# A change to a kernel

A Trainium2 kernel in raw Bass. Each change is traced through the code before it is run; then its result is given, and at the end why.

## The inputs

From the reference program:

~~~python
D_MODEL = 1024
BATCH = 1
SEQ = 512
DEPTH = 2
N_MIXERS = 2
EPS = 1e-6
A_EXPAND = 2
A_WIDTH = A_EXPAND * D_MODEL
A_CHUNK = 128
A_HEADS = 16
A_HEAD_DIM = A_WIDTH // A_HEADS
B_GROUPS = ((128, 1), (512, 4), (2048, 16))
B_N_GROUPS = len(B_GROUPS)
B_HEADS = 16
B_HEAD_DIM = 64
B_WIDTH = B_HEADS * B_HEAD_DIM
B_QKV = B_N_GROUPS * 3 * B_WIDTH
B_TOTAL_HEADS = B_N_GROUPS * B_HEADS
REL_BUCKETS = 32
REL_EXACT = 8
REL_MAX_DISTANCE = 1024
N_A_LAYERS = (DEPTH + 1) // 2
N_B_LAYERS = DEPTH // 2
NEG_INF = -1e30
N_MEM = 256
N_A_LAYERS_2 = DEPTH // 2
N_B_LAYERS_2 = DEPTH - N_A_LAYERS_2
QBLOCK = 128
TOK_HEADS = 12
HEAD_DIM = 64
MEM_HEADS = 4
MEM_HEAD_DIM = 64
TOK_WIDTH = TOK_HEADS * HEAD_DIM
MEM_WIDTH = MEM_HEADS * MEM_HEAD_DIM
MIX_WIDTH = TOK_WIDTH + MEM_WIDTH
MLA_Q_RANK = 256
MLA_KV_RANK = 128
MLA_NOPE = 64
MLA_ROPE = 32
MLA_V = HEAD_DIM
ROPE_THETA = 10000.0
MLA_IN = MLA_Q_RANK + MLA_KV_RANK + MLA_ROPE + MEM_WIDTH
NSA_GROUPS = 2
NSA_BRANCHES = 3
def setup_inputs(seed=0):
    out = dict(first_inputs(seed))
    for name, value in second_inputs(seed + 1).items():
        if name != "x":
            out[name + "_2"] = value
    return out
def setup_inputs(seed=0):
    import zlib
    import numpy as np
    out = dict(_drawn_inputs(seed))
    spreads = {}
    factors = {'mla_q_norm_g_2': 8.0,
     'mla_kv_norm_g_2': 8.0,
     'cmp_pos_2': 5.051,
     'cmp_b1_2': 28.338,
     'mem_2': 2.824,
     'w_mem_kv_2': 2.788}
    for name, (base, spread) in spreads.items():
        noise = np.random.default_rng([zlib.crc32(name.encode()), seed]).standard_normal(out[name].shape)
        drawn = base * np.exp(spread * noise) if base else spread * noise
        out[name] = __import__('jax').numpy.asarray(drawn.astype(out[name].dtype))
    for name, factor in factors.items():
        out[name] = (out[name] * factor).astype(out[name].dtype)
    return out
~~~

## The kernel

This version passes the check below. Parts that the changes do not touch are left out, as marked.

~~~python
import math
from contextlib import ExitStack
import numpy as np
import concourse.bass as bass
from concourse import mybir
F32 = mybir.dt.float32
F32R = mybir.dt.float32r
ALU = mybir.AluOpType
ACT = mybir.ActivationFunctionType
AX = mybir.AxisListType
P = 128
SEQ, D = 512, 1024
TT = SEQ // P
KD = D // P
# ... lines 15 to 22 left out
N_MEM = 256
HEADS = 12
MLA_QR, MLA_KVR, MLA_NOPE, MLA_ROPE = 256, 128, 64, 32
# ... lines 26 to 45 left out
class Counts:
    def __init__(self, known):
        self.known, self.total, self.value = known, {}, {}
    def step(self, name, *labels, by=1):
        self.total[name] = self.total.get(name, 0) + by
        for label in labels or (None,):
            self.value[name, label] = self.total[name]
        return by
# ... lines 54 to 60 stand in the diff
    cmp_pt_copied cmp_scored cmp_shifted cmp_weighted dve_step exp_done
    g_read gains_loaded gate_read group_diffs group_exps group_weights
    h1_zeroed half_ready head_turned heads_turned hidden_high hidden_split
    hot_loaded ident_loaded kv_copied kv_kept kvf_read masked
    maxed mem_high mem_kv_back mem_kv_copied mem_kv_stored mem_loaded
    mem_split mem_turned mix_const0 mix_ready mix_split ngates_read
    nq_read nsa_const o0_permuted o1_weighted o_read p_turned
# ... lines 68 to 78 left out
    panels, ids = [], {}
# ... lines 80 to 95 left out
    for part, c in (("u", 0), ("u", 1), ("g", 0), ("g", 1), ("u", 2), ("g", 2), ("u", 3), ("g", 3)):
# ... lines 97 to 100 left out
        for hf in range(2):
# ... lines 102 to 144 left out
        for kk in range(2):
# ... lines 146 to 154 left out
def build(nc, A, out, scratch, ctx, counts):
    step, at = counts.step, counts.at
    sem = {name: ctx.enter_context(nc.semaphore(name)) for name in SIGNALS.split()}
    panels, ids, widths = weight_panels(A)
    base = [(nc.sbuf_base + 63) // 64 * 64]
    def at_off(name, shape, off, dt=F32):
        return nc.alloc_sbuf_tensor_at(name, shape, dt, offset=off)
    def place(nbytes):
        base[0] += nbytes
        return base[0] - nbytes
    KB = 1024
    ident = at_off("ident", [P, P], place(512))
# ... lines 167 to 169 left out
    XTH = at_off("xt_high", [P, KD, SEQ], xt0, F32R)
    XTL = at_off("xt_low", [P, KD, SEQ], xt0 + 16 * KB, F32R)
    gb0 = place(8 * KB)
    GB = [at_off(f"gain{i}", [P, D], gb0 + 4 * KB * i) for i in range(2)]
    r0 = place(8 * KB)
    R = [at_off(f"row{i}", [P, D], r0 + 4 * KB * i) for i in range(2)]
    G = at_off("gate_rows", [P, 4, 512], r0)
    raw0 = place(16 * KB)
    RAW = [at_off(f"raw{i}", [P, 2048], raw0 + 8 * KB * i) for i in range(2)]
    w0 = place(32 * KB)
    WH = [at_off(f"w_high{i}", [P, 2048], w0 + 8 * KB * i, F32R) for i in range(2)]
    WL = [at_off(f"w_low{i}", [P, 2048], w0 + 16 * KB + 8 * KB * i, F32R) for i in range(2)]
# ... lines 182 to 187 stand in the diff
    HTL = at_off("hidden_low", [P, KF, SEQ], rg + 44 * KB, F32R)
    ps = [ctx.enter_context(nc.psum_tensor(f"bank{i}", [P, 512], F32)) for i in range(8)]
# ... lines 190 to 197 left out
    BS = at_off("b_s_all", [P, 2048], r0)
    MTH = at_off("mem_high", [P, KD, N_MEM], rg + 32 * KB, F32R)
    MTL = at_off("mem_low", [P, KD, N_MEM], rg + 40 * KB, F32R)
    KVS = at_off("mem_kv_out", [P, 2, 4, N_MEM], rg + 48 * KB)
    MEM = at_off("mem_rows", [P, 2, D], rg + 56 * KB)
# ... lines 203 to 215 stand in the diff
    bS = at_off("b_norm", [P, TT, 16], rg + 80 * KB + 2304)
# ... lines 217 to 224 stand in the diff
    ZR = at_off("mla_c", [P, TT, 416], r0)
# ... lines 226 to 285 left out
    SS = small[:, 0:16]
# ... lines 287 to 299 left out
    def task(scores, view, scale, bias, heads, turns, values, finish, width):
        return dict(scores=scores, view=view, scale=scale, bias=bias, heads=heads, turns=turns,
                    values=values, finish=finish, width=width)
    def heads_of(rows, t, h0, n):
        return rows[:, t, :].rearrange("p (h d) -> p h d", d=64)[:, h0:h0 + 2 * n - 1:2, :]
    def keys_reversed(w, h0, n, lo, hi):
# ... lines 306 to 311 stand in the diff
                for j in range(4):
                    sc, hd, tn, va = [], [], [], []
                    for e in range(2):
                        h = 4 * (j // 2) + 2 * e + j % 2
                        s = 64 * (j % 2)
                        sc.append((e * 256 + lo, e * 256 + hi, bQT[s:s + 64, h // 2, P * b:P * b + P],
# ... lines 318 to 347 left out
    def row_task(out, q, k, scale, bias, W, v, pair, o, t, gate=None, first=True, last=True):
        n = len(out)
        s = n % 8
        tk = task([(0, W, q, k)], lambda t, W=W: t[:, 0:W], scale, bias,
                  [(0, W, NM[:, s:s + 1], DS[:, s:s + 1])],
                  [(P * w, P) for w in range(W // P)],
                  [v(w) for w in range(W // P)], gate, (NM[:, s:s + 1], 1, 0))
        tk.update(bank=6 + pair % 2, rows=slice(o, o + 64), cols=slice(P * t, P * t + P), first=first, last=last,
                  pair=pair, opens=o == 0 and t == 0 and first, closes=o == 64 and t == TT - 1 and last)
# ... lines 357 to 365 left out
    def mla_tasks():
        out = []
        for j in range(HEADS // 2):
            for t in range(TT):
                for h in (2 * j, 2 * j + 1):
                    W = P * (t + 1)
# ... lines 372 to 375 left out
    def nsa_tasks():
        out = []
        for i in range(HEADS // 2):
            for t in range(TT):
                for br in range(2):
                    for g in range(2):
                        W = P * (t + 1)
# ... lines 383 to 387 left out
    ATT = {}
    for g in range(3):
        for hf in range(2):
# ... lines 391 to 398 left out
        sp.dma_start(ident[:], A["ident"]).then_inc(sem["ident_loaded"], step("ident_loaded", by=16))
# ... lines 400 to 407 left out
                sp.wait_ge(sem["w_low_ready"], at("w_low_ready", g - 2))
# ... lines 409 to 420 left out
    def _(pe):
        def mm3(o, lh, ll, rh, rl, start, stop):
            pe.matmul(o, lh, rh, start=start, stop=False, skip_group_check=True)
            pe.matmul(o, lh, rl, start=False, stop=False, skip_group_check=True)
            return pe.matmul(o, ll, rh, start=False, stop=stop, skip_group_check=True)
        def early_half(name, jobs, s, panel_done=True):
            g = ids[name][0]
            pe.wait_ge(sem["w_low_ready"], at("w_low_ready", g))
# ... lines 429 to 439 left out
                ins.then_inc(sem["product_done"], step("product_done", ("panel", g)))
        def product(name, nk, jobs, free, after_rows=None, between=None):
            gs = ids[name]
            for i, g in enumerate(gs):
                if between and i == 1:
                    between()
                if after_rows and i == 0:
                    early_half(name, jobs, after_rows)
                    continue
                pe.wait_ge(sem["w_low_ready"], at("w_low_ready", g))
                for j, (o, operands) in enumerate(jobs):
                    if i == 0:
                        free(j)
                    for kk in range(nk):
                        ins = mm3(o, *operands(kk, i * nk + kk, WH[g % 2], WL[g % 2]),
                                  i == 0 and kk == 0, i == len(gs) - 1 and kk == nk - 1)
                    last = i == len(gs) - 1
                    labels = ([("acc", name, j)] if last else []) + ([("panel", g)] if j == len(jobs) - 1 else [])
                    if labels:
                        ins.then_inc(sem["product_done"], step("product_done", *labels))
        def feature(w, c, xh, xl, n=SEQ):
            def operands(kk, k, wh, wl):
                a = kk * w + c
                return wh[:, a:a + P], wl[:, a:a + P], xh[:, k, 0:n], xl[:, k, 0:n]
            return operands
        def token(w, c, n, tokens, xh, xl):
            def operands(kk, k, wh, wl):
                a = kk * w + c
                return xh[:, k, tokens], xl[:, k, tokens], wh[:, a:a + n], wl[:, a:a + n]
            return operands
        def down(name, kt, hh, hl, ready, free, s):
# ... lines 471 to 480 left out
                pe.wait_ge(sem["w_low_ready"], at("w_low_ready", g))
# ... lines 482 to 485 left out
                ins.then_inc(sem["product_done"], step("product_done", ("panel", g)))
            for t in range(TT):
# ... lines 488 to 492 left out
                        pe.wait_ge(sem["w_low_ready"], at("w_low_ready", g))
# ... lines 494 to 496 left out
                labels = [("acc", name, t)]
                if t == TT - 1:
                    labels += [("panel", gs[-2]), ("panel", gs[-1])]
                ins.then_inc(sem["product_done"], step("product_done", *labels))
            for t in (TT - 2, TT - 1):
                turn_row(s, t)
        def turn_row(s, t):
# ... lines 504 to 508 left out
            for k in range(KD):
# ... lines 510 to 557 stand in the diff
            for u in range(N // 2 + 3):
                if u < N // 2:
                    a, b = 2 * u, 2 * u + 1
                    if u >= 2:
                        pe.wait_ge(sem["masked"], at("masked", (name, b - 4)))
                    for n in (a, b):
                        (lo, hi, q, k), = tasks[n]["scores"]
                        pe.matmul(ps[n % 4][:, lo:hi], q, k, start=True,
                                  stop=True).then_inc(sem["scored"], step("scored", (name, n)))
                if 2 <= u < N // 2 + 2:
                    for m in (2 * u - 4, 2 * u - 3):
                        pe.wait_ge(sem["p_scaled"], at("p_scaled", (name, m)))
                        if m >= 2:
                            pe.wait_ge(sem["pt_copied"], at("pt_copied", (name, m - 2)))
                        for i, (c, w) in enumerate(tasks[m]["turns"]):
                            ins = pe.transpose(ps[4 + m % 2][0:w, i * P:(i + 1) * P], SBs[m % 6][:, c:c + w], ident[:])
                        ins.then_inc(sem["p_turned"], step("p_turned", (name, m)))
                if u >= 3:
                    a, b = 2 * u - 6, 2 * u - 5
                    pe.wait_ge(sem["pt_copied"], at("pt_copied", (name, b)))
                    if tasks[a]["opens"] and tasks[a]["pair"] >= 2:
                        pe.wait_ge(sem["pair_split"], at("pair_split", (name, tasks[a]["pair"] - 2)))
                    parts = len(tasks[a]["values"])
                    for i in range(parts):
                        for m in (a, b):
                            tk = tasks[m]
                            ins = pe.matmul(ps[tk["bank"]][tk["rows"], tk["cols"]], tk["values"][i],
                                            PTs[m % 4][:, i * P:(i + 1) * P],
# ... lines 586 to 594 stand in the diff
                pe.wait_ge(sem["mix_ready"], at("mix_ready", (name, t)))
                for k in range(KD):
                    ins = pe.transpose(ps[2 * t + k // 4][:, (k % 4) * P:(k % 4 + 1) * P],
                                       src[:, t, k * P:(k + 1) * P], ident[:])
                ins.then_inc(sem["turned"], step("turned", (name, t)))
        def bias_rows():
# ... lines 601 to 606 left out
            ins.then_inc(sem["bias_multiplied"], step("bias_multiplied"))
# ... lines 608 to 632 left out
        setA, setB = (0, 1, 2, 3), (4, 5, 6, 7)
# ... lines 634 to 641 left out
                pe.wait_ge(sem["bias_copied"], at("bias_copied"))
# ... lines 643 to 668 left out
        for c in range(4):
            if c >= 2:
                product(("u", c), 4, [(ps[setB[j]][:], feature(512, j * P, XTH, XTL)) for j in range(4)],
                        lambda j, c=c: pe.wait_ge(sem["spatial_read"], at("spatial_read", 12 + j)) if c == 2 else pe.wait_ge(sem["u_read"], at("u_read", (c - 1, j))))
            product(("g", c), 4, [(ps[setA[j]][:], feature(512, j * P, XTH, XTL)) for j in range(4)],
                    lambda j, c=c: pe.wait_ge(sem["spatial_read"], at("spatial_read", 8 + j)) if c == 0 else pe.wait_ge(sem["g_read"], at("g_read", (c - 1, j))))
        def gmlp_free():
# ... lines 676 to 709 stand in the diff
            f = (l, i)
            for c in range(5):
                product(("gate", l, i, c), 4, [(ps[setA[j]][:], feature(512, j * P, XTH, XTL)) for j in range(4)],
# ... lines 713 to 720 left out
            def free():
                pe.wait_ge(sem["up_read"], at("up_read", (f, 5, 1)))
            down(("down", l, i), KF, HTH, HTL,
                 lambda k: pe.wait_ge(sem["hidden_split"], at("hidden_split", (f, k // 4))) if k % 4 == 0 else None, free, then)
# ... lines 725 to 744 left out
                    def operands(kk, k, wh, wl):
                        return (CTH[:, 2, tile(t)], CTL[:, 2, tile(t)], wh[:, n * 512:n * 512 + 512],
                                wl[:, n * 512:n * 512 + 512])
# ... lines 748 to 778 left out
                pe.wait_ge(sem["w_low_ready"], at("w_low_ready", g))
# ... lines 780 to 791 left out
                ins.then_inc(sem["product_done"], step("product_done", *labels))
# ... lines 793 to 858 left out
    def _(act):
        done = [0]
        def prepare(g):
            while done[0] <= min(g, len(panels) - 1):
                n = done[0]
                act.wait_ge(sem[f"panel_loaded{n % 2}"], at(f"panel_loaded{n % 2}", n))
                if n >= 2:
                    act.wait_ge(sem["product_done"], at("product_done", ("panel", n - 2)))
                w = widths[n]
                act.activation(WH[n % 2][:, 0:w], RAW[n % 2][:, 0:w], ACT.Copy).then_inc(sem["w_high_ready"], step("w_high_ready", n))
                done[0] += 1
        def after(name, j, labels_only=False):
            if j == 0:
                prepare(ids[name][-1] + 1)
            act.wait_ge(sem["product_done"], at("product_done", ("acc", name, j)))
        def split_turned(s, t, hh, perm=False):
            act.wait_ge(sem["turned"], at("turned", (s, t)))
            for b in range(2):
                dst = hh[:, 4 * b:4 * b + 4, t:SEQ:4] if perm else hh[:, 4 * b:4 * b + 4, t * P:(t + 1) * P]
                ins = act.activation(dst, ps[2 * t + b][:].rearrange("p (k n) -> p k n", k=4), ACT.Copy)
            ins.then_inc(sem["turned_high"], step("turned_high", (s, t)))
        def rows(s, y=None):
# ... lines 881 to 883 left out
            for t in range(TT + 1):
                if t < TT:
                    if kind in ("post", "post_pre"):
                        act.wait_ge(sem["product_done"], at("product_done", ("acc", y, t)))
# ... lines 888 to 891 left out
                        for half in range(2):
                            ins = act.activation(R[t % 2][:, 512 * half:512 * half + 512], ps[2 * t + half][:], ACT.Square,
                                                 accum_out=SS[:, 4 * t + half:4 * t + half + 1])
# ... lines 895 to 902 left out
                    if kind in ("pre", "post_pre"):
                        act.activation(R[t % 2][:], X[:, t, :], ACT.Square,
                                              accum_out=SS[:, 4 * t + 2:4 * t + 3]).then_inc(sem["squared_x"], step("squared_x", (s, t)))
                if y and t == TT - 1:
                    act.wait_ge(sem["product_done"], at("product_done", ("acc", y, t)))
                    prepare(ids[y][-1] + 1)
                if t >= 1 and s != "l12":
# ... lines 910 to 933 stand in the diff
            HH = MIX[name][0]
            for n in range(N + 8):
                if n < N:
                    act.wait_ge(sem["masked"], at("masked", (name, n)))
                    for a, b, m, d in tasks[n]["heads"]:
                        ins = act.activation(SBs[n % 6][:, a:b], SBs[n % 6][:, a:b], ACT.Exp, bias=m, scale=-1.0,
                                             accum_out=d)
                    ins.then_inc(sem["exp_done"], step("exp_done", (name, n)))
                if 4 <= n < N + 4:
                    m = n - 4
                    act.wait_ge(sem["p_turned"], at("p_turned", (name, m)))
                    if m >= 4:
                        act.wait_ge(sem["weighted"], at("weighted", (name, m - 4)))
                    w = P * len(tasks[m]["turns"])
                    act.activation(PTs[m % 4][:, 0:w], ps[4 + m % 2][:, 0:w], ACT.Copy).then_inc(sem["pt_copied"], step("pt_copied", (name, m)))
# ... lines 949 to 954 left out
                        act.wait_ge(sem["weighted"], at("weighted", (name, n - 8)))
# ... lines 956 to 984 left out
        def g_part(c):
# ... lines 986 to 992 left out
            for j in range(4):
                h = 4 * c + j
                act.wait_ge(sem["y_multiplied"], at("y_multiplied", h))
                act.activation(YH[:, h, :], U[:, c % 2, j, :], ACT.Copy).then_inc(sem["y_high_ready"], step("y_high_ready", h))
# ... lines 997 to 1005 left out
        rows("s1", "a_out")
        act.wait_ge(sem["xt_ready"], at("xt_ready", ("s1", TT - 1)))
        act.wait_ge(sem["rows_done"], at("rows_done", ("s1", TT - 1)))
        for src, dst, a in ((XTH, XWH, SEQ - 64), (XTH, XWH, 0), (XTL, XWL, SEQ - 64), (XTL, XWL, 0)):
# ... lines 1010 to 1037 stand in the diff
            f = (l, i)
            for c in range(6):
                gname = ("gate", l, i, c) if c < 5 else ("last", l, i)
                ng = 4 if c < 5 else 2
                for j in range(ng):
                    after(gname, j)
                    if c:
                        act.wait_ge(sem["hidden_split"], at("hidden_split", (f, c - 1)))
                    act.activation(G[:, j, :], ps[j][:], ACT.Silu).then_inc(sem["gate_read"], step("gate_read", (f, c, j)))
# ... lines 1047 to 1057 left out
        for t in range(TT):
# ... lines 1059 to 1062 left out
            act.activation(mPT[0][:, 0:256], ZR[:, t, 0:256], ACT.Square,
                                  accum_out=SS[:, t:t + 1]).then_inc(sem["c_read"], step("c_read", t))
# ... lines 1065 to 1102 left out
        ins = act.activation(VV[:, :, 0, :], ps[3][:].rearrange("p (t n) -> p t n", t=TT), ACT.Copy)
# ... lines 1104 to 1158 left out
    def _(dve):
        done = [0]
        chain = [0]
        def prepare(g):
            while done[0] <= min(g, len(panels) - 1):
                n = done[0]
                w = widths[n]
                dve.wait_ge(sem["w_high_ready"], at("w_high_ready", n))
                dve.tensor_tensor(WL[n % 2][:, 0:w], RAW[n % 2][:, 0:w], WH[n % 2][:, 0:w].bitcast(F32),
                                         ALU.subtract).then_inc(sem["w_low_ready"], step("w_low_ready", n))
                done[0] += 1
# ... lines 1170 to 1173 left out
        def after(name, j):
            if j == 0:
                prepare(ids[name][-1] + 1)
            dve.wait_ge(sem["product_done"], at("product_done", ("acc", name, j)))
# ... lines 1178 to 1184 left out
        def rows(s, y=None):
# ... lines 1186 to 1188 left out
            for t in range(TT + 1):
# ... lines 1190 to 1194 left out
                        dve.wait_ge(sem["product_done"], at("product_done", ("acc", y, t)))
# ... lines 1196 to 1227 left out
                                                        in1=GB[0 if kind == "pre" else 1][:], op0=ALU.mult, op1=ALU.mult).then_inc(sem["rows_done"], step("rows_done", (s, t)))
                if y and t == TT - 1:
# ... lines 1230 to 1264 stand in the diff
            HH, HL = MIX[name]
            for n in range(N + 9):
                if n < N:
                    tk = tasks[n]
                    m_ap = tk["width"][0]
                    sb, sc = tk["view"](SBs[n % 6]), tk["view"](ps[n % 4])
                    if name == "nsa" and n < 96 and n % 16 == 0:
                        i = n // 16
                        if i >= 2:
                            dve.wait_ge(sem["masked"], at("masked", (name, 16 * (i - 1) - 1)))
# ... lines 1275 to 1280 left out
                        dve.wait_ge(sem["p_turned"], at("p_turned", (name, n - 6)))
                    dve.wait_ge(sem["scored"], at("scored", (name, n)))
                    if tk["bias"] is not None:
                        ins = dve.tensor_tensor_reduce(sb, sc, tk["bias"], -tk["scale"], BIG, ALU.add, ALU.min, m_ap)
                    else:
                        ins = dve.tensor_scalar(sb, sc, -tk["scale"], BIG, ALU.mult, ALU.min, accum_out=m_ap)
                    ins.then_inc(sem["masked"], step("masked", (name, n)))
                if 2 <= n < N + 2:
                    m = n - 2
                    tk = tasks[m]
                    rd = RD[:, m % 8:m % 8 + 1]
                    dve.wait_ge(sem["exp_done"], at("exp_done", (name, m)))
# ... lines 1293 to 1300 left out
                    dve.wait_ge(sem["weighted"], at("weighted", (name, n - 8)))
                    dve.tensor_tensor(nOC[:, j, :], ps[tasks[n - 8]["bank"]][:], nOC[:, j, :],
                                      ALU.add).then_inc(sem["pair_summed"], step("pair_summed", j))
# ... lines 1304 to 1322 left out
                dve.wait_ge(sem["bias_multiplied"], at("bias_multiplied"))
                dve.tensor_copy(BROW[0:16, 0:384], ps[4][0:16, 0:384])
                dve.tensor_copy(BROW[0:16, 384:896], ps[5][0:16, :]).then_inc(sem["bias_copied"], step("bias_copied"))
# ... lines 1326 to 1331 left out
        dve.wait_ge(sem["bias_stored"], at("bias_stored"))
# ... lines 1333 to 1356 left out
        dve.wait_ge(sem["b_s_loaded"], at("b_s_loaded"))
        dve.wait_ge(sem["mem_kv_stored"], at("mem_kv_stored"))
        for h in range(A_HEADS):
            dve.wait_ge(sem["spatial_done"], at("spatial_done", h))
            bias = BS[:, h * P:h * P + P].rearrange("p (c n) -> p c n", c=1).to_broadcast([P, TT, P])
# ... lines 1362 to 1381 left out
        y_part(2)
# ... lines 1383 to 1398 stand in the diff
        link(dve.tensor_tensor(bS[:], bS[:], bD[:, 2], ALU.add))
        link(dve.reciprocal(bS[:], bS[:]))
# ... lines 1401 to 1424 stand in the diff
            ins.then_inc(sem["mix_ready"], step("mix_ready", ("b", t)))
# ... lines 1426 to 1438 left out
                    dve.wait_ge(sem["product_done"], at("product_done", ("acc", uname, j if c < 5 else j + 2)))
# ... lines 1440 to 1531 left out
        dve.wait_ge(sem["product_done"], at("product_done", ("acc", "nsa_gates", 0)))
# ... lines 1533 to 1543 left out
        def keep(t):
            dve.wait_ge(sem["cmp_weighted"], at("cmp_weighted", t))
            cols = slice(t * P, t * P + P)
            dve.tensor_copy(nOC[:, 0:4, cols], ps[4][:].rearrange("p (j n) -> p j n", j=4))
            dve.tensor_copy(nOC[:, 4:6, cols], ps[5][:, 0:256].rearrange("p (j n) -> p j n", j=2)).then_inc(sem["cmp_o_read"], step("cmp_o_read", t))
# ... lines 1549 to 1573 left out
        def load(dst, src, name, label=None):
# ... lines 1575 to 1609 left out
        pool.wait_ge(sem["bias_copied"], at("bias_copied"))
        for g in range(3):
            load(scratch[f"bias{g}"], BROW[0:16, BIAS_AT[g]:BIAS_AT[g] + BIAS_W[g]], "bias_stored")
        pool.wait_ge(sem["bias_stored"], at("bias_stored"))
# ... lines 1614 to 1632 left out
                    pool.wait_ge(sem["masked"], at("masked", (prev, len(ATT[prev][0]) - 1)))
# ... lines 1634 to 1636 left out
                pool.wait_ge(sem["bias_loaded"], at("bias_loaded", (g, hf)))
                if (g, hf) == (0, 1):
                    pool.wait_ge(sem["o_read"], at("o_read", (("b", 0, 1), 15)))
                    pool.wait_ge(sem["exp_done"], at("exp_done", (("b", 0, 1), 15)))
# ... lines 1641 to 1673 left out
        pool.wait_ge(sem["product_done"], at("product_done", ("panel", ids["down", 0, 1][-3])))
# ... lines 1675 to 1711 left out
    for g, (w, at) in enumerate(zip(BIAS_W, BIAS_AT)):
# ... lines 1713 to 1757 left out
~~~

## The check

Each version is built for the chip and then run in the instruction-level simulator with its race detector on. The run must end, and the outputs must be finite and agree with the reference within bounds. A version can fail by a data race, a semaphore race, a deadlock, NaN or inf, wrong values, a read of memory that it has not written, or a refusal by the build. The simulator fills memory that was never written with NaN and refuses most reads of bytes that still belong to an earlier tile.

## Change 1, to the kernel above

~~~diff
--- before.py
+++ after.py
@@ -54,7 +54,7 @@
     def at(self, name, label=None):
         return self.known[name, label] if self.known else 1
 SIGNALS = """
-    b_s_loaded bgate_read bias_copied bias_loaded bias_multiplied bias_stored
+    b_s_loaded bgate_read gate_kept bias_copied bias_loaded bias_multiplied bias_stored
     bk_read blocks_ready bq_read bv_read c_high c_normed
     c_read c_rows c_split c_turned cmp_done cmp_exp
     cmp_hidden_done cmp_hidden_ready cmp_kept cmp_o_read cmp_p_ready cmp_p_turned
@@ -182,6 +182,7 @@
     kept0 = place(3 * KB)
     KCT = at_off("cmp_keys", [P, NC], kept0)
     VC4 = at_off("cmp_values", [P, 2, 64], kept0 + 256)
+    pt0 = place(2 * KB)
     rg = place(88 * KB)
     assert base[0] <= nc.sbuf_usable_end, base[0]
     HTH = at_off("hidden_high", [P, KF, SEQ], rg, F32R)
@@ -203,13 +204,13 @@
     BROW = at_off("bias_rows", [P, BIAS_ALL], rg + 72 * KB)
     HOT = at_off("bucket_hot", [P, BIAS_ALL], rg + 76 * KB)
     RB = at_off("rel_table", [P, 48], rg + 80 * KB)
-    bQT = at_off("b_q_t", [P, 4, SEQ], rg)
-    bKT = at_off("b_k_t", [P, 4, SEQ], rg + 8 * KB)
+    bQs = [at_off(f"b_q_t{i}", [P, 4, SEQ], a) for i, a in enumerate((rg, r0))]
+    bKs = [at_off(f"b_k_t{i}", [P, 4, SEQ], a) for i, a in enumerate((rg + 8 * KB, rg + 56 * KB))]
     bV = at_off("b_v_rows", [P, TT, 512], rg + 16 * KB)
     bO = [at_off(f"b_o{g}", [P, TT, D], rg + (24 + 16 * g) * KB) for g in range(3)]
     bON = at_off("b_o0_natural", [P, TT, D], rg + 40 * KB)
     bSB = [at_off(f"b_p{i}", [P, 512], rg + a * KB) for i, a in enumerate((72, 74, 84, 86))]
-    bPT = [at_off(f"b_pt{i}", [P, 512], rg + (76 + 2 * i) * KB) for i in range(2)]
+    bPT = [at_off(f"b_pt{i}", [P, 512], a) for i, a in enumerate((rg + 76 * KB, rg + 78 * KB, pt0, kept0))]
     bM = at_off("b_negmax", [P, 3, TT, 16], rg + 80 * KB)
     bD = at_off("b_sums", [P, 3, TT, 16], rg + 80 * KB + 768)
     bE = at_off("b_weights", [P, 3, TT, 16], rg + 80 * KB + 1536)
@@ -217,8 +218,8 @@
     bMN = at_off("b_negmax_natural", [P, TT, 16], rg + 83 * KB)
     bDN = at_off("b_sums_natural", [P, TT, 16], rg + 83 * KB + 256)
     BG = at_off("b_bias", [P, 2048], gb0)
-    XWH = at_off("xt_wrap_high", [P, KD, P], r0, F32R)
-    XWL = at_off("xt_wrap_low", [P, KD, P], r0 + 4 * KB, F32R)
+    XWH = at_off("xt_wrap_high", [P, KD, P], rg + 24 * KB, F32R)
+    XWL = at_off("xt_wrap_low", [P, KD, P], rg + 28 * KB, F32R)
     bG = at_off("b_gate", [P, TT, D], rg)
     bHH = at_off("b_y_high", [P, KD, SEQ], rg + 40 * KB, F32R)
     bHL = at_off("b_y_low", [P, KD, SEQ], rg + 56 * KB, F32R)
@@ -306,6 +307,7 @@
         return bass.AP(BG, h0 * w + w - 1 - lo, [[2048, P], [2 * w, n], [-1, hi - lo]])
     def dilated_tasks(g, hf):
         out = []
+        bQT, bKT = bQs[(2 * g + hf) % 2], bKs[(g, hf) == (0, 1)]
         if g == 0:
             for b in range(TT):
                 lo, hi = (64 if b == 0 else 0), (192 if b == TT - 1 else 256)
@@ -510,48 +512,56 @@
                 ins = pe.transpose(ps[2 * t + k // 4][:, (k % 4) * P:(k % 4 + 1) * P],
                                    src[:, k * P:(k + 1) * P], ident[:])
             ins.then_inc(sem["turned"], step("turned", (s, t)))
-        def attend(name, first, last):
+        def attend_slot(name, s):
             tasks, SBs, PTs = ATT[name]
             N = len(tasks)
-            def turn(m):
+            if s % 2 == 0 and s < N:
+                if s == 0:
+                    pe.wait_ge(sem["bk_read"], at("bk_read", (name[1], name[2], 3)))
+                else:
+                    pe.wait_ge(sem["masked"], at("masked", (name, s - 1)))
+                count = len(tasks[s]["scores"])
+                for e in range(count):
+                    for m in (s, s + 1):
+                        a, b, q, k = tasks[m]["scores"][e]
+                        ins = pe.matmul(ps[4 + m % 2][:, a:b], q, k, start=True, stop=True)
+                        if e == count - 1:
+                            ins.then_inc(sem["scored"], step("scored", (name, m)))
+            if 2 <= s < N + 2:
+                m = s - 2
                 pe.wait_ge(sem["exp_done"], at("exp_done", (name, m)))
-                if m >= 2:
-                    pe.wait_ge(sem["pt_copied"], at("pt_copied", (name, m - 2)))
+                if m >= 1:
+                    pe.wait_ge(sem["pt_copied"], at("pt_copied", (name, m - 1)))
                 for i, (a, w) in enumerate(tasks[m]["turns"]):
-                    ins = pe.transpose(ps[4 + m % 2][0:w, i * P:(i + 1) * P], SBs[m % 4][:, a:a + w], ident[:])
+                    ins = pe.transpose(ps[6][0:w, i * P:(i + 1) * P], SBs[m % 4][:, a:a + w], ident[:])
                 ins.then_inc(sem["p_turned"], step("p_turned", (name, m)))
-            def weigh(m):
-                pe.wait_ge(sem["pt_copied"], at("pt_copied", (name, m)))
-                if m >= 2:
-                    pe.wait_ge(sem["o_read"], at("o_read", (name, m - 2)))
-                for c, parts in tasks[m]["values"]:
-                    for i, (K, a, v) in enumerate(parts):
-                        ins = pe.matmul(ps[6 + m % 2][:, c:c + 64], PTs[m % 2][0:K, a:a + P], v,
-                                        start=i == 0, stop=i == len(parts) - 1)
-                ins.then_inc(sem["weighted"], step("weighted", (name, m)))
-            for u in range(first, last):
-                if u < N // 2:
-                    n = 2 * u
-                    if u < 2:
-                        pe.wait_ge(sem["bv_read"], at("bv_read", (name[1], name[2], n + 1)))
-                    else:
-                        pe.wait_ge(sem["masked"], at("masked", (name, n - 3)))
-                    count = len(tasks[n]["scores"])
-                    for e in range(count):
-                        for m in (n, n + 1):
-                            a, b, q, k = tasks[m]["scores"][e]
-                            ins = pe.matmul(ps[m % 4][:, a:b], q, k, start=True, stop=True)
-                            if e == count - 1:
-                                ins.then_inc(sem["scored"], step("scored", (name, m)))
-                if 2 <= u < N // 2 + 2:
-                    m = 2 * u - 4
-                    turn(m)
-                    if m:
-                        weigh(m - 1)
-                    turn(m + 1)
-                    weigh(m)
-                if u == N // 2 + 2:
-                    weigh(N - 1)
+            if s % 2 and 5 <= s < N + 4:
+                if s == 5:
+                    pe.wait_ge(sem["bv_read"], at("bv_read", (name[1], name[2], 3)))
+                else:
+                    pe.wait_ge(sem["o_read"], at("o_read", (name, s - 6)))
+                for m in (s - 5, s - 4):
+                    pe.wait_ge(sem["pt_copied"], at("pt_copied", (name, m)))
+                    for c, parts in tasks[m]["values"]:
+                        o = 256 * (m % 2) + c
+                        for i, (K, a, v) in enumerate(parts):
+                            ins = pe.matmul(ps[7][:, o:o + 64], PTs[m % 4][0:K, a:a + P], v,
+                                            start=i == 0, stop=i == len(parts) - 1)
+                    ins.then_inc(sem["weighted"], step("weighted", (name, m)))
+        def product_beside(name, jobs, free, attention, slot):
+            gs = ids[name]
+            for i, g in enumerate(gs):
+                pe.wait_ge(sem["w_low_ready"], at("w_low_ready", g))
+                for j, (o, operands) in enumerate(jobs):
+                    if i == 0:
+                        free(j)
+                    for kk in range(4):
+                        ins = mm3(o, *operands(kk, i * 4 + kk, WH[g % 2], WL[g % 2]), i == 0 and kk == 0, i == 1 and kk == 3)
+                    labels = ([("acc", name, j)] if i else []) + ([("panel", g)] if j == len(jobs) - 1 else [])
+                    if labels:
+                        ins.then_inc(sem["product_done"], step("product_done", *labels))
+                    attend_slot(attention, slot)
+                    slot += 1
         def attend_pairs(name):
             tasks, SBs, PTs = ATT[name]
             N = len(tasks)
@@ -586,9 +596,6 @@
                                             start=tk["first"] and i == 0, stop=tk["last"] and i == parts - 1)
                             if i == parts - 1:
                                 ins.then_inc(sem["weighted"], step("weighted", (name, m)))
-        def attend_tail(name):
-            half = len(ATT[name][0]) // 2
-            attend(name, half, half + 3)
         def turn_mix(name):
             src = mixes[name][0]
             for t in range(TT):
@@ -676,34 +683,32 @@
             pe.wait_ge(sem["u_read"], at("u_read", (3, 3)))
             pe.wait_ge(sem["g_read"], at("g_read", (3, 3)))
         down("a_out", 16, YH, YL, lambda k: pe.wait_ge(sem["y_split"], at("y_split", k)), gmlp_free, "s1")
-        for g in range(3):
-            for hf in range(2):
-                prev = None if (g, hf) == (0, 0) else (("b", g, hf - 1) if hf else ("b", g - 1, 1))
-                if prev:
-                    pe.wait_ge(sem["masked"], at("masked", (prev, len(ATT[prev][0]) - 1)))
-                product(("b", g, hf, "q"), 4, [(ps[setA[j]][:], feature(512, j * P, XTH, XTL)) for j in range(4)],
-                        lambda j: None, None if prev else "s1",
-                        (lambda prev=prev: attend_tail(prev)) if prev else None)
-                product(("b", g, hf, "k"), 4, [(ps[setB[j]][:], feature(512, j * P, XTH, XTL)) for j in range(4)],
-                        lambda j, prev=prev: pe.wait_ge(sem["o_read"], at("o_read", (prev, len(ATT[prev][0]) - 1))) if prev else None)
-                if g == 0:
-                    pe.wait_ge(sem["wrap_ready"], at("wrap_ready"))
-                    jobs = [(ps[setA[0]][:], token(512, 0, 512, slice(0, P), XWH, XWL))]
-                    jobs += [(ps[setA[t]][:], token(512, 0, 512, slice(t * P - 64, t * P + 64), XTH, XTL))
-                             for t in range(1, TT)]
-                else:
-                    jobs = [(ps[setA[t]][:], token(512, 0, 512, slice(t, SEQ, 4), XTH, XTL)) for t in range(TT)]
-                product(("b", g, hf, "v"), 4, jobs, lambda j, g=g, hf=hf: pe.wait_ge(sem["bq_read"], at("bq_read", (g, hf, j))))
-                pe.wait_ge(sem["bk_read"], at("bk_read", (g, hf, 3)))
-                attend(("b", g, hf), 0, len(ATT["b", g, hf][0]) // 2)
-        last = ("b", 2, 1)
+        def b_jobs(g, part):
+            if part in "qk":
+                return [(ps[j][:], feature(512, j * P, XTH, XTL)) for j in range(4)]
+            if g == 0:
+                return [(ps[0][:], token(512, 0, 512, slice(0, P), XWH, XWL))] + [
+                    (ps[t][:], token(512, 0, 512, slice(t * P - 64, t * P + 64), XTH, XTL)) for t in range(1, TT)]
+            return [(ps[t][:], token(512, 0, 512, slice(t, SEQ, 4), XTH, XTL)) for t in range(TT)]
+        product(("b", 0, 0, "q"), 4, b_jobs(0, "q"), lambda j: None, "s1")
+        product(("b", 0, 0, "k"), 4, b_jobs(0, "k"), lambda j: pe.wait_ge(sem["bq_read"], at("bq_read", (0, 0, j))))
+        pe.wait_ge(sem["wrap_ready"], at("wrap_ready"))
+        product(("b", 0, 0, "v"), 4, b_jobs(0, "v"), lambda j: pe.wait_ge(sem["bk_read"], at("bk_read", (0, 0, j))))
+        prev = (0, 0)
+        for g, hf in ((0, 1), (1, 0), (1, 1), (2, 0), (2, 1)):
+            f = (g, hf)
+            product_beside(("b", g, hf, "q"), b_jobs(g, "q"),
+                           lambda j: pe.wait_ge(sem["bv_read"], at("bv_read", (*prev, j))), ("b", *prev), 0)
+            product_beside(("b", g, hf, "k"), b_jobs(g, "k"),
+                           lambda j: pe.wait_ge(sem["bq_read"], at("bq_read", (*f, j))), ("b", *prev), 8)
+            product_beside(("b", g, hf, "v"), b_jobs(g, "v"),
+                           lambda j: pe.wait_ge(sem["bk_read"], at("bk_read", (*f, j))), ("b", *prev), 16)
+            prev = f
         for c in range(2):
-            product(("b_gate", c), 4, [(ps[4 * c + t][:], token(512, 0, 512, slice(t, SEQ, 4), XTH, XTL))
-                                       for t in range(TT)],
-                    lambda j, c=c: pe.wait_ge(sem["masked"], at("masked", (last, len(ATT[last][0]) - 1))) if c == 0 else
-                    pe.wait_ge(sem["o_read"], at("o_read", (last, len(ATT[last][0]) - 1))),
-                    None, (lambda: attend_tail(last)) if c == 0 else None)
-        pe.wait_ge(sem["bgate_read"], at("bgate_read", 1))
+            product_beside(("b_gate", c), [(ps[t][:], token(512, 0, 512, slice(t, SEQ, 4), XTH, XTL)) for t in range(TT)],
+                           lambda j, c=c: pe.wait_ge(sem["gate_kept"], at("gate_kept", j)) if c else
+                           pe.wait_ge(sem["bv_read"], at("bv_read", (2, 1, j))), ("b", 2, 1), 8 * c)
+        pe.wait_ge(sem["bgate_read"], at("bgate_read"))
         turn_mix("b")
         down("b_out", 8, bHH, bHL, lambda k: None, lambda: pe.wait_ge(sem["mix_split"], at("mix_split", ("b", TT - 1))), "s2")
         def ffn(l, i, s, then, between=None):
@@ -910,24 +915,21 @@
                     split_turned(s, t - 1, XTH)
                 if y and t == TT - 1:
                     prepare(ids[y][-1] + 2)
-        def attend(name):
+        def attend_slot(name, s):
             tasks, SBs, PTs = ATT[name]
             N = len(tasks)
-            for n in range(N + 3):
-                if n < N:
-                    act.wait_ge(sem["maxed"], at("maxed", (name, n)))
-                    for a, b, m, d in tasks[n]["heads"]:
-                        ins = act.activation(SBs[n % 4][:, a:b], SBs[n % 4][:, a:b], ACT.Exp, bias=m, accum_out=d)
-                    ins.then_inc(sem["exp_done"], step("exp_done", (name, n)))
-                if n == 3:
-                    prepare(ids[name + ("v",)][-1] + 2)
-                if n >= 3:
-                    m = n - 3
-                    act.wait_ge(sem["p_turned"], at("p_turned", (name, m)))
-                    if m >= 2:
-                        act.wait_ge(sem["weighted"], at("weighted", (name, m - 2)))
-                    w = P * len(tasks[m]["turns"])
-                    act.activation(PTs[m % 2][:, 0:w], ps[4 + m % 2][:, 0:w], ACT.Copy).then_inc(sem["pt_copied"], step("pt_copied", (name, m)))
+            if 2 <= s < N + 2:
+                m = s - 2
+                act.wait_ge(sem["p_turned"], at("p_turned", (name, m)))
+                if m >= 4:
+                    act.wait_ge(sem["weighted"], at("weighted", (name, m - 4)))
+                w = P * len(tasks[m]["turns"])
+                act.activation(PTs[m % 4][:, 0:w], ps[6][:, 0:w], ACT.Copy).then_inc(sem["pt_copied"], step("pt_copied", (name, m)))
+            if s < N:
+                act.wait_ge(sem["maxed"], at("maxed", (name, s)))
+                for a, b, m, d in tasks[s]["heads"]:
+                    ins = act.activation(SBs[s % 4][:, a:b], SBs[s % 4][:, a:b], ACT.Exp, bias=m, accum_out=d)
+                ins.then_inc(sem["exp_done"], step("exp_done", (name, s)))
         def attend_pairs(name):
             tasks, SBs, PTs = ATT[name]
             N = len(tasks)
@@ -1010,28 +1012,54 @@
             b = 0 if a else 64
             ins = act.activation(dst[:, :, b:b + 64], src[:, :, a:a + 64].bitcast(F32), ACT.Copy)
         ins.then_inc(sem["wrap_ready"], step("wrap_ready"))
-        for g in range(3):
-            for hf in range(2):
+        def keep(g, hf, part, j):
+            if part == "q":
+                act.activation(bQs[(2 * g + hf) % 2][:, j, :], ps[j][:], ACT.Copy).then_inc(sem["bq_read"], step("bq_read", (g, hf, j)))
+            if part == "k":
+                act.activation(bKs[(g, hf) == (0, 1)][:, j, :], ps[j][:], ACT.Copy).then_inc(sem["bk_read"], step("bk_read", (g, hf, j)))
+            if part == "v":
+                act.activation(bV[:, j, :], ps[j][:], ACT.Copy).then_inc(sem["bv_read"], step("bv_read", (g, hf, j)))
+        for part in "qkv":
+            for j in range(4):
+                after(("b", 0, 0, part), j)
+                keep(0, 0, part, j)
+            prepare(ids["b", 0, 0, part][-1] + 2)
+        prev = (0, 0)
+        for g, hf in ((0, 1), (1, 0), (1, 1), (2, 0), (2, 1)):
+            for i, part in enumerate("qkv"):
+                name = ("b", g, hf, part)
                 for j in range(4):
-                    after(("b", g, hf, "q"), j)
-                    act.activation(bQT[:, j, :], ps[j][:], ACT.Copy).then_inc(sem["bq_read"], step("bq_read", (g, hf, j)))
-                prepare(ids["b", g, hf, "q"][-1] + 2)
+                    attend_slot(("b", *prev), 8 * i + j)
+                prepare(ids[name][0] + 2)
                 for j in range(4):
-                    after(("b", g, hf, "k"), j)
-                    act.activation(bKT[:, j, :], ps[4 + j][:], ACT.Copy).then_inc(sem["bk_read"], step("bk_read", (g, hf, j)))
-                prepare(ids["b", g, hf, "k"][-1] + 2)
-                for t in range(4):
-                    after(("b", g, hf, "v"), t)
-                    act.activation(bV[:, t, :], ps[t][:], ACT.Copy).then_inc(sem["bv_read"], step("bv_read", (g, hf, t)))
-                attend(("b", g, hf))
+                    act.wait_ge(sem["product_done"], at("product_done", ("acc", name, j)))
+                    keep(g, hf, part, j)
+                    attend_slot(("b", *prev), 8 * i + 4 + j)
+                prepare(ids[name][1] + 2)
+            prev = (g, hf)
+        last = ("b", 2, 1)
+        for j in range(4):
+            attend_slot(last, j)
+        prepare(ids["b_gate", 0][0] + 2)
+        for j in range(4):
+            act.wait_ge(sem["product_done"], at("product_done", ("acc", ("b_gate", 0), j)))
+            if j == 2:
+                act.wait_ge(sem["scored"], at("scored", (last, len(ATT[last][0]) - 1)))
+            act.activation(bG[:, j, 0:512], ps[j][:], ACT.Copy).then_inc(sem["gate_kept"], step("gate_kept", j))
+            attend_slot(last, 4 + j)
+        prepare(ids["b_gate", 0][1] + 2)
+        attend_slot(last, 8)
         act.wait_ge(sem["group_diffs"], at("group_diffs"))
         act.activation(bE[:], bE[:], ACT.Exp).then_inc(sem["group_exps"], step("group_exps"))
-        for c in range(2):
-            for t in range(TT):
-                after(("b_gate", c), t)
-                ins = act.activation(bG[:, t, 512 * c:512 * c + 512], ps[4 * c + t][:], ACT.Silu)
-            ins.then_inc(sem["bgate_read"], step("bgate_read", c))
-            prepare(ids["b_gate", c][-1] + 2)
+        attend_slot(last, 9)
+        act.wait_ge(sem["gate_kept"], at("gate_kept", 3))
+        act.activation(bG[:, :, 0:512], bG[:, :, 0:512], ACT.Silu)
+        prepare(ids["b_gate", 1][0] + 2)
+        for j in range(4):
+            act.wait_ge(sem["product_done"], at("product_done", ("acc", ("b_gate", 1), j)))
+            ins = act.activation(bG[:, j, 512:1024], ps[j][:], ACT.Silu)
+        ins.then_inc(sem["bgate_read"], step("bgate_read"))
+        prepare(ids["b_gate", 1][1] + 2)
         turned_mix("b")
         rows("s2", "b_out")
         def ffn(l, i):
@@ -1230,35 +1258,34 @@
                     prepare(ids[y][-1] + 1)
                 if t >= 1 and s != "l12":
                     low_turned(s, t - 1, XTH, XTL, "xt_ready")
-        def attend(name):
+        def attend_slot(name, s):
             tasks, SBs, PTs = ATT[name]
             N = len(tasks)
-            for n in range(N + 5):
-                if n < N:
+            if s % 2 == 0 and s < N:
+                if s == 0:
+                    dve.wait_ge(sem["bias_loaded"], at("bias_loaded", name[1:]))
+                for n in (s, s + 1):
                     tk = tasks[n]
                     m_ap, nh, b = tk["width"]
                     if n >= 4:
                         dve.wait_ge(sem["p_turned"], at("p_turned", (name, n - 4)))
                     if name[1] == 0 and (n < 4 or n >= 12):
-                        if n < 4 and name[2] == 1:
-                            dve.wait_ge(sem["p_turned"], at("p_turned", (("b", 0, 0), 12 + n)))
                         c = 0 if n < 4 else 192
                         dve.memset(SBs[n % 4][:].rearrange("p (e c) -> p e c", e=2)[:, :, c:c + 64], 0.0)
                     dve.wait_ge(sem["scored"], at("scored", (name, n)))
                     sv = tk["view"]
-                    dve.scalar_tensor_tensor(out=sv(SBs[n % 4][:]), in0=sv(ps[n % 4][:]), scalar=tk["scale"],
+                    dve.scalar_tensor_tensor(out=sv(SBs[n % 4][:]), in0=sv(ps[4 + n % 2][:]), scalar=tk["scale"],
                                              in1=tk["bias"], op0=ALU.mult, op1=ALU.add).then_inc(sem["masked"], step("masked", (name, n)))
                     dve.wait_ge(sem["masked"], at("masked", (name, n)))
                     dve.tensor_reduce(m_ap, sv(SBs[n % 4][:]), AX.X, ALU.max, negate=True).then_inc(sem["maxed"], step("maxed", (name, n)))
-                if n == 5:
-                    prepare(ids[name + ("v",)][-1] + 2)
-                if n >= 5:
-                    m = n - 5
+            if s % 2 and 5 <= s < N + 4:
+                dve.wait_ge(sem["weighted"], at("weighted", (name, s - 4)))
+                for m in (s - 5, s - 4):
                     kind, dst, arg = tasks[m]["finish"]
                     if m == 0 and name == ("b", 1, 0):
                         dve.wait_ge(sem["o0_permuted"], at("o0_permuted"))
-                    dve.wait_ge(sem["weighted"], at("weighted", (name, m)))
-                    dve.tensor_copy(dst, ps[6 + m % 2][:, 0:arg].rearrange("p (h d) -> p h d", d=64)).then_inc(sem["o_read"], step("o_read", (name, m)))
+                    o = 256 * (m % 2)
+                    dve.tensor_copy(dst, ps[7][:, o:o + arg].rearrange("p (h d) -> p h d", d=64)).then_inc(sem["o_read"], step("o_read", (name, m)))
         def attend_pairs(name):
             tasks, SBs, PTs = ATT[name]
             N = len(tasks)
@@ -1383,16 +1410,29 @@
         prepare(ids["u", 3][-1] + 2)
         y_part(3)
         rows("s1", "a_out")
-        for g in range(3):
-            for hf in range(2):
-                prepare(ids["b", g, hf, "v"][-1] + 1)
-                dve.wait_ge(sem["bias_loaded"], at("bias_loaded", (g, hf)))
-                attend(("b", g, hf))
+        prepare(ids["b", 0, 0, "v"][-1] + 2)
+        prev = (0, 0)
+        for g, hf in ((0, 1), (1, 0), (1, 1), (2, 0), (2, 1)):
+            for i, part in enumerate("qkv"):
+                for half in range(2):
+                    for j in range(4):
+                        attend_slot(("b", *prev), 8 * i + 4 * half + j)
+                    prepare(ids["b", g, hf, part][half] + 2)
+            prev = (g, hf)
+        last = ("b", 2, 1)
+        for j in range(4):
+            attend_slot(last, j)
+        prepare(ids["b_gate", 0][0] + 2)
+        for j in range(4, 8):
+            attend_slot(last, j)
+        dve.wait_ge(sem["maxed"], at("maxed", (last, len(ATT[last][0]) - 1)))
         link(dve.tensor_tensor(bS[:], bM[:, 0], bM[:, 1], ALU.min))
         link(dve.tensor_tensor(bS[:], bS[:], bM[:, 2], ALU.min))
         for g in range(3):
             ins = dve.tensor_tensor(bE[:, g], bS[:], bM[:, g], ALU.subtract)
         ins.then_inc(sem["group_diffs"], step("group_diffs"))
+        prepare(ids["b_gate", 0][1] + 2)
+        attend_slot(last, 9)
         dve.wait_ge(sem["group_exps"], at("group_exps"))
         link(dve.tensor_tensor(bD[:], bD[:], bE[:], ALU.mult))
         link(dve.tensor_tensor(bS[:], bD[:, 0], bD[:, 1], ALU.add))
@@ -1401,24 +1441,22 @@
         for g in range(3):
             ins = dve.tensor_tensor(bE[:, g], bE[:, g], bS[:], ALU.mult)
         ins.then_inc(sem["group_weights"], step("group_weights"))
+        attend_slot(last, 11)
         dve.wait_ge(sem["group_weights"], at("group_weights"))
-        prepare(ids["b_gate", 0][-1] + 1)
+        dve.wait_ge(sem["o_read"], at("o_read", (last, len(ATT[last][0]) - 1)))
+        prepare(ids["b_gate", 1][0] + 2)
         def weighted(g, t):
             o = bO[g][:, t, :].rearrange("p (h d) -> p h d", d=64)
             w = bE[:, g, t, :].rearrange("p (h d) -> p h d", d=1).to_broadcast([P, 16, 64])
             return o, w
         for t in range(TT):
-            if t == 1:
-                prepare(ids["b_gate", 0][-1] + 2)
-            if t == 2:
-                prepare(ids["b_gate", 1][-1] + 1)
             for g in (0, 2):
                 o, w = weighted(g, t)
                 link(dve.tensor_tensor(o, o, w, ALU.mult))
             link(dve.tensor_tensor(bO[0][:, t, :], bO[0][:, t, :], bO[2][:, t, :], ALU.add))
             dve.wait_ge(sem["o1_weighted"], at("o1_weighted", t))
             link(dve.tensor_tensor(bO[0][:, t, :], bO[0][:, t, :], bO[1][:, t, :], ALU.add))
-        dve.wait_ge(sem["bgate_read"], at("bgate_read", 1))
+        dve.wait_ge(sem["bgate_read"], at("bgate_read"))
         prepare(ids["b_gate", 1][-1] + 2)
         for t in range(TT):
             ins = dve.tensor_tensor(bO[0][:, t, :], bO[0][:, t, :], bG[:, t, :], ALU.mult)
~~~

### Trace

1. Hunks in order.
 - SIGNALS gains `gate_kept`.
 - `pt0 = place(2 * KB)` is inserted before `rg`.
 - `bQs` lies at rg and r0; `bKs` at rg+8K and rg+56K; `bPT` grows to four (rg+76K, rg+78K, pt0, kept0); `XWH`/`XWL` move from r0 to rg+24K..32K.
 - `dilated_tasks` chooses Q and K buffers by (g, hf).
 - PE: `attend` becomes `attend_slot` (scores in banks 4/5, turns in 6, values in 7); `product_beside` puts one slot after each job; all B products use banks 0..3.
 - ACT: slots, `keep`, a raw gate copy, Silu later.
 - DVE: slots, reordered group weights, `prepare` after each half.

2. Space. Visible places: ident 0.5K, XT 32K, gains 8K, rows 8K, raw 16K, w 32K, kept 3K, pt 2K, rg 88K. X and `small` are placed in the unprinted lines 167-169, so the total against `nc.sbuf_usable_end` cannot be formed. If X is 16K, the sum is 205.5K against about 208K, before `small` and the base. It is tight. `bPT[3]` needs 2K of kept0's 3K.

3. Task counts. For g=0, 4 blocks × 4 gives N=16. For g=1,2 the body is left out. The gate phase runs ACT slots 0..9 (= N+2) and DVE up to 11 (= N+3), which fits N=8. Products offer 24 slots; N=16 needs at most slot 19.

4. Does a middle trip cycle? Take s=7.
 - PE: turn m=5 waits `exp_done` 5 (ACT slot 5) and `pt_copied` 4 (ACT slot 6). It then waits `o_read` 1 (DVE slot 5) and `pt_copied` 2, 3 (ACT slots 4, 5), and gives `weighted` 2, 3.
 - ACT: waits `p_turned` 5 (PE slot 7), `weighted` 1 (PE slot 5), `maxed` 7 (DVE slot 6).
 - DVE: waits `weighted` 3.
 At s=8, PE scores 8, 9 wait `masked` 7 from DVE slot 6, and DVE waits `p_turned` 4, 5 from PE slots 6, 7. Every edge goes to an earlier slot or to an earlier point of the same one.

5. Banks. Banks 4/5: the next pair waits `masked` (s-1), the later of the two DVE reads. Bank 6: each turn waits the preceding copy. Bank 7: tasks m and m+1 share it at columns 0 and 256. Does a `start` clear the other group's bits? Per the Trainium skill's PSUM page it does, but clears no data; each group runs start to stop before the next opens, so nothing accumulates after the clear. DVE waits `weighted` (s-4), the later one, before reading, and PE waits `o_read` (s-6) before rewriting. A width `arg` above 256 would spill; four 64-wide outputs make exactly 256, though the g≥1 lines are unseen.

6. Hand-over between attentions. Slot 2 of the new one writes bank 6; PE already waited `pt_copied` (N-1) before the last `weighted`. Banks 4/5: PE passed `exp_done` (N-1), which follows the masks. Bank 7 at new s=5: PE needs old `o_read` (N-1). DVE's new masks follow its old `o_read` in program order, and the new `weighted` descends from them through `exp_done`; DVE is strict FIFO per the Trainium skill, so this is ordered.

7. Removed wait: `p_turned` (("b",0,0), 12+n) before the memset. In (0,1) the memset precedes `scored`. Is the old PE read of SBs still open? DVE slot 19 of (0,0) waited `weighted` 15, which comes after `pt_copied` 15 and `p_turned` 15. Covered.

8. Buffers.
 - Q alternates: (0,1) writes r0 while (0,0) reads rg. r0 held R; `rows_done` ("s1", TT-1) is waited by ACT, and the PE turns of R precede the q products.
 - K: (1,1) rewrites `bKs[0]`, which (1,0) reads. ACT's copy waits acc k job 0, which PE issues at position 12, after scores that end at slot 6. Matmuls complete in program order. For (0,1) beside (0,0), whose scores run to slot 14, the separate `bKs[1]` is used. rg+56K is `bO[2]` only from g=2.
 - V: the copy waits acc v job 0, issued after slot 19, where the last N=16 `weighted` sits.
 - PTs[m%4]: ACT waits `weighted` (m-4); for m<4 of a new name, `p_turned` of that name follows the old weighing on PE.

9. XWH at rg+24K overlaps `bO[0]`. Its last reader is the (0,1) v product. `bO[0]` gets the permuted rows from Pool only after `o_read` (("b",0,1), 15), much later. The a_out operands are consumed before `xt_ready` of s1. Whether another stream holds rg+24K then is in left-out lines.

10. Panels. First half: `prepare(ids[name][0] + 2)` on ACT needs `product_done` of the first panel, incremented before slot 3. DVE waits the matching `w_high_ready` after its slots 0..3. PE's next product needs exactly that panel, and its second half needs ids[1]+2, prepared after slots 4..7. At the start, (0,0) v's last +2 gives both (0,1) q panels. There is no ring here, assuming panels stand in q, k, v order.

11. Bias. Pool waits `masked` (prev, last), loads BG, and DVE slot 0 waits `bias_loaded` (g, hf). For (0,1) Pool then waits its `o_read` 15 and `exp_done` 15, neither of which needs the next bias. (1,0) waits `o0_permuted` at m=0 before overwriting bON's bytes.

12. Gate. `bG[:, j, 0:512]` starts at rg+4j K; j=2, 3 overlap `bKs[0]`, read by (2,1). ACT at j=2 waits `scored` (last, 7), given in PE slot 6 after job 2. That needs `masked` 5 from DVE slot 4, and slot 5 on ACT is already done, so no block. j=0, 1 overlap only `bQs[0]`, while (2,1) uses r0. Gate 1 writes bank j after `gate_kept` j.

13. Tail. ACT slot 8, then `group_diffs` (DVE after slot 7), Exp, slot 9. DVE slot 9 waits `weighted` 5 (PE slot 9, fed by ACT slots 6 to 8). DVE then waits `group_exps`, ahead of slot 11, whose `weighted` 7 needs ACT slot 9 and DVE slot 9. No loop. The bM reads follow the explicit `maxed` wait. The bD product follows `group_exps`, which ACT issues after the last Exp. The weighting of `bO[2]` follows the new `o_read` wait. Silu in place follows `gate_kept` 3. `bgate_read` now has the None label, and both printed waits use it. `turn_mix` rewrites all eight banks behind `bgate_read` and `mix_ready`, which DVE gives after its last bank 7 read.

14. Weighing. No printed line yields a fault. Riskiest is the single `bV` and `bKs[0]` rewritten beside attention, closed by the acc waits of step 8; next is the memset, closed by `weighted` 15. What remains is the space total and unseen SP, Pool and task lines. The forecast is a pass.

Verdict before the run: it passes the check (chance of passing: 77 in 100).

### Result

The version passed the check. It also gave the right result on a Trainium2 chip.

## Why change 1 passed

A near version failed with a data race:

~~~text
PsumBankConflict: PSUM bank conflict (core 0): DVE READ(bank7) and the earlier PE WRITE(bank7) both use PSUM bank 7, partitions 0-31, and nothing orders them: the earlier instruction is PE instruction #2335 and engine DVE is only synchronized with PE instructions through #2331.
Prior Instruction I-3258 :  PE Matmult out=[dt.float32@bank7_set+320:[[512, 128], [1, 64]]] in=[dt.float32@b_v_rows_89_set+704:[[2048, 128], [1, 64]], dt.float32@b_pt1_99_set+384:[[512, 128], [1, 128]]] start_tensor_calc=False stop_tensor_calc=True tile_size=(128, 128) tile_position=(0, 0)  update:S[weighted]++1
[cut]
~~~

From that version to this one:

~~~diff
--- before.py
+++ after.py
@@ -1280,9 +1280,9 @@
                     dve.tensor_reduce(m_ap, sv(SBs[n % 4][:]), AX.X, ALU.max, negate=True).then_inc(sem["maxed"], step("maxed", (name, n)))
             if s % 2 and 5 <= s < N + 4:
+                dve.wait_ge(sem["weighted"], at("weighted", (name, s - 4)))
                 for m in (s - 5, s - 4):
                     kind, dst, arg = tasks[m]["finish"]
                     if m == 0 and name == ("b", 1, 0):
                         dve.wait_ge(sem["o0_permuted"], at("o0_permuted"))
-                    dve.wait_ge(sem["weighted"], at("weighted", (name, m)))
                     o = 256 * (m % 2)
                     dve.tensor_copy(dst, ps[7][:, o:o + arg].rearrange("p (h d) -> p h d", d=64)).then_inc(sem["o_read"], step("o_read", (name, m)))
~~~

The change puts two tasks' value products into one PSUM bank. PE writes `ps[7][:, o:o + 64]` with `o = 256 * (m % 2) + c` for m = s-5 and then s-4, each ending in its own `weighted` increment; DVE copies both out of bank 7. The columns are disjoint, but the Trainium skill's PSUM page makes the hazard bank × quadrant, whatever the address: a TensorE write and a VectorE read there at once collide.

So DVE must wait for the second task before reading even the first. `dve.wait_ge(sem["weighted"], at("weighted", (name, s - 4)))`, placed ahead of the copy loop, does that. In the other direction PE's `o_read` wait on s-6 covers the later copy of the previous pair before it writes bank 7 again.

The near version waited `at("weighted", (name, m))` inside the loop, so the copy for m = s-5 could run while PE wrote m = s-4. The message shows this: the prior write is at `bank7_set+320` (256+64, the odd task's half), reads `b_pt1`, and DVE "is only synchronized with PE instructions through #2331" while the write is #2335. The reader's own columns are not printed; it is likely the copy of the even task at column 0.

The trace in hindsight. Step 5 decided it: "DVE waits `weighted` (s-4), the later one, before reading, and PE waits `o_read` (s-6) before rewriting". Step 14 ranked `bV`, `bKs[0]` and the memset as riskiest, while the near failure lay in bank 7. Unproved, not false: step 8's "scores that end at slot 6", for (1,1) beside (1,0), holds only if N=8, which rests on left-out task lines; nothing printed contradicts it. The pass settles the space total left open in step 2, and for the simulated run the doubts about `arg`, panel order and the unseen queues (steps 5, 9, 10).

To carry over. When two tasks are packed into different columns of one PSUM bank, check that the reader on another engine waits for the last write of the whole group, since the hazard goes by bank and quadrant, not by column.
